# A change to a kernel

A Trainium2 kernel in Tile. Each change is traced through the code before it is run; then its result is given, and at the end why.

## The inputs

From the reference program:

~~~python
D_MODEL = 1024
BATCH = 1
SEQ = 256
DEPTH = 2
SSD_D_INNER = D_MODEL
SSD_HEADDIM = 64
SSD_HEADS = SSD_D_INNER // SSD_HEADDIM
SSD_GROUPS = 2
SSD_HPG = SSD_HEADS // SSD_GROUPS
SSD_STATE = 128
SSD_CONV = 4
SSD_CHUNK = 128
SSD_CONV_DIM = SSD_D_INNER + 2 * SSD_GROUPS * SSD_STATE
RET_HEADS = 4
RET_QK_DIM = 128
RET_HEAD_V = D_MODEL // RET_HEADS
RET_CHUNK = 128
ROPE_BASE = 10000.0
ATT_Q_HEADS = 16
ATT_KV_HEADS = 2
ATT_GROUP = ATT_Q_HEADS // ATT_KV_HEADS
ATT_HEAD_DIM = D_MODEL // ATT_Q_HEADS
WINDOW = 128
ATT_BLOCK = 128
REL_BUCKETS = 32
REL_MAX_EXACT = REL_BUCKETS // 2
REL_MAX_DIST = 128
N_BRANCH = 3
BRANCH_WIDTH = D_MODEL
D_FF = 2816
EPS = 1e-6
NEG = -1e30
IN_WIDTH = sum(IN_SPLIT_SIZES)
kernel_name = "hybrid_ssd_retention_swa_macaron"
~~~

The reference program's inputs, by name, type and shape:

~~~text
x: float32 [1, 256, 1024]
ffn1_pre_g: float32 [2, 1024]
ffn1_post_g: float32 [2, 1024]
w_ffn1_in: float32 [2, 1024, 5632]
w_ffn1_out: float32 [2, 2816, 1024]
mix_pre_g: float32 [2, 1024]
mix_post_g: float32 [2, 1024]
w_in: float32 [2, 1024, 10000]
conv_w: float32 [2, 4, 1536]
conv_b: float32 [2, 1536]
dt_bias: float32 [2, 16]
a_log: float32 [2, 16]
d_skip: float32 [2, 16]
ssd_norm_g: float32 [2, 1024]
ret_gn_g: float32 [2, 1024]
attn_sinks: float32 [2, 16]
rel_bias: float32 [32, 16]
b_gate: float32 [2, 3072]
w_branch: float32 [2, 3, 1024, 1024]
w_out: float32 [2, 1024, 1024]
ffn2_pre_g: float32 [2, 1024]
ffn2_post_g: float32 [2, 1024]
w_ffn2_in: float32 [2, 1024, 5632]
w_ffn2_out: float32 [2, 2816, 1024]
~~~

## The kernel

This version passes the check below. Parts that the changes do not touch are left out, as marked.

~~~python
import math
from contextlib import ExitStack
import numpy as np
import concourse.bass as bass
import concourse.tile as tile
from concourse import mybir
F32 = mybir.dt.float32
R = mybir.dt.float32r
AF = mybir.ActivationFunctionType
ALU = mybir.AluOpType
AX = mybir.AxisListType
P = 128
T = 256
NT = 2
D = 1024
DEPTH = 2
DFF = 2816
EPS = 1e-6
NEG = -1e30
KD = D // P
KF = DFF // P
NFC = DFF // 256
AK0, DT0, AQ0, RQ0, RK0 = 6672, 2560, 5648, 2576, 3088
RV0, RG0, XBC0, Z0, GATE0 = 3600, 4624, 1024, 0, 6928
WIN_COLS = [AQ0, AQ0 + 512, RQ0, RK0, RV0, RV0 + 512, XBC0, XBC0 + 512, XBC0 + 1024,
            RG0, RG0 + 512, GATE0 + 2 * D, GATE0 + 2 * D + 512, Z0, Z0 + 512,
            GATE0 + D, GATE0 + D + 512, GATE0, GATE0 + 512]
N4, N2, N1 = 17, 11, 6
class Trunk:
    def __init__(self, ctx, tc, A, last=None):
        self.tc, self.nc, self.A = tc, tc.nc, A
        pool = lambda name, bufs, **k: ctx.enter_context(tc.tile_pool(name=name, bufs=bufs, **k))
        self.const = pool("const", 1)
        self.big = pool("big", 1)
        self.rawp = pool("raw", 4)
        self.hlp = pool("hl", 8)
        self.gp = pool("gain", 3)
        self.sm = pool("small", 3)
        self.dram = pool("dram", 1, space=bass.MemoryType.DRAM)
        self.acc = pool("acc", 5, space=bass.MemoryType.PSUM)
        self.pst = pool("pst", 3, space=bass.MemoryType.PSUM)
        self.gens = []
    def t4(self, shape, dtype=F32, name="t4"):
        return self.big.tile([P] + shape, dtype, tag="t4", name=name, bufs=N4)
    def t2(self, shape, dtype=F32, name="t2"):
        return self.big.tile([P] + shape, dtype, tag="t2", name=name, bufs=N2)
    def t1(self, shape, dtype=F32, name="t1"):
        return self.big.tile([P] + shape, dtype, tag="t1", name=name, bufs=N1)
    def split(self, hi, lo, src):
        nc = self.nc
        nc.scalar.copy(out=hi, in_=src)
        nc.vector.tensor_tensor(out=lo, in0=src, in1=hi.bitcast(F32), op=ALU.subtract)
    def units(self, w_ap, u, width=512):
        nc = self.nc
        out = []
        for h in range(2):
            raw = self.rawp.tile([P, 2, width], F32, tag="raw", name="raw")
            nc.sync.dma_start(out=raw, in_=w_ap[2 * u + h].rearrange("p (k n) -> p k n", k=2))
            hl = self.hlp.tile([P, 2, 2, width], R, tag="hl", name="hl")
            self.split(hl[:, 0], hl[:, 1], raw)
            out += [(hl[:, 0, k], hl[:, 1, k]) for k in range(2)]
        return out
    def mm3(self, ps, xh, xl, wh, wl, start, stop):
        mm = self.nc.tensor.matmul
        mm(ps, xh, wl, start=start, stop=False)
        mm(ps, xh, wh, start=False, stop=False)
        mm(ps, xl, wh, start=False, stop=stop)
    def gemm(self, xT, t, slots, width=512):
        ps = self.acc.tile([P, 512], F32, tag="acc", name="acc")
        n = len(slots)
        ts = slice(t * P, t * P + P)
        for k, (wh, wl) in enumerate(slots):
            x = xT[k // 2]
            self.mm3(ps[:, :width], x[:, k % 2, 0, ts], x[:, k % 2, 1, ts], wh, wl, k == 0, k == n - 1)
        return ps
    def gain(self, name, l, off=0):
        g = self.gp.tile([P, D], F32, tag="gain", name="gain")
        self.nc.gpsimd.dma_start(out=g, in_=self.A[name][l, off:off + D].partition_broadcast(P))
        return g
    def small(self, n=1, name="s"):
        return self.sm.tile([P, n], F32, tag=f"sm{n}_{name}", name=name)
    def rstd(self, ss, eps):
        nc = self.nc
        v = self.small(1, "v")
        nc.vector.scalar_tensor_tensor(out=v, in0=ss[:, 0:1], scalar=eps, in1=ss[:, 1:2],
                                       op0=ALU.add, op1=ALU.add)
        r = self.small(1, "r")
        nc.gpsimd.tensor_tensor(out=r, in0=v, in1=self.mhalf, op=ALU.pow)
        return r
    def sumsq(self, parts, scale):
        ss = self.small(2, "ss")
        for i, p in enumerate(parts):
            j = self.t2([512], name="junk")
            self.nc.scalar.activation(out=j, in_=p, func=AF.Square, scale=scale, accum_out=ss[:, i:i + 1])
        return ss
    def transposed(self, dst, src, t):
        nc = self.nc
        ts = slice(t * P, t * P + P)
        n = src.shape[-1] // P
        for q in range(0, n, 4):
            m = min(4, n - q)
            ps = self.pst.tile([P, 4, P], F32, tag="pst", name="pT")
            for j in range(m):
                nc.tensor.transpose(ps[:, j], src[:, (q + j) * P:(q + j + 1) * P], self.ident)
            for j in range(0, m, 2):
                d = dst[(q + j) // 2]
                self.split(d[:, :, 0, ts], d[:, :, 1, ts], ps[:, j:j + 2])
    def new_T(self, n, name):
        return [self.t4([2, 2, T], R, name) for _ in range(n)]
    def prenorm(self, xT, t, g):
        nc = self.nc
        x = self.x
        r = self.rstd(self.sumsq([x[:, t, 0:512], x[:, t, 512:1024]], 1.0 / 32), EPS)
        xn = self.t4([D], name="xn")
        for i in range(2):
            s = slice(512 * i, 512 * i + 512)
            nc.vector.scalar_tensor_tensor(out=xn[:, s], in0=x[:, t, s], scalar=r, in1=g[:, s],
                                           op0=ALU.mult, op1=ALU.mult)
        self.transposed(xT, xn, t)
    def postnorm(self, t, ps, g, scale, eps):
        nc = self.nc
        x = self.x
        r = self.rstd(self.sumsq(ps, scale / 32), eps)
        tmp = self.t4([D], name="pn")
        for i in range(2):
            s = slice(512 * i, 512 * i + 512)
            nc.vector.scalar_tensor_tensor(out=tmp[:, s], in0=ps[i], scalar=r, in1=g[:, s],
                                           op0=ALU.mult, op1=ALU.mult)
            nc.vector.tensor_tensor(out=x[:, t, s], in0=x[:, t, s], in1=tmp[:, s], op=ALU.add)
    def pump(self, n=1):
        for _ in range(n):
            for g in list(self.gens):
                r = next(g, "done")
                if r == "done":
                    self.gens.remove(g)
                if r != "wait":
                    break
    def finish(self, g):
        for r in g:
            assert r != "wait"
        if g in self.gens:
            self.gens.remove(g)
    def copy(self, out, in_):
        self.flip = not getattr(self, "flip", False)
        if self.flip:
            self.nc.scalar.copy(out=out, in_=in_)
        else:
            self.nc.vector.tensor_copy(out=out, in_=in_)
    def pbank(self, dtype=F32):
        return self.pst.tile([P, 4, P], dtype, tag="pst", name="pb")
    def setup(self):
        nc, A = self.nc, self.A
        self.x = self.const.tile([P, NT, D], F32, name="x")
        for t in range(NT):
            nc.sync.dma_start(out=self.x[:, t], in_=A["x"][0, t * P:t * P + P])
        self.identr = self.const.tile([P, P], R, name="identr")
        ng = self.t1([P], name="ng")
        nc.gpsimd.dma_start(out=ng, in_=A["c_ident"])
        nc.vector.tensor_copy(out=self.identr, in_=ng)
        self.ident = self.identr.bitcast(F32)
        self.mhalf = self.const.tile([P, 1], F32, name="mhalf")
        nc.gpsimd.memset(self.mhalf, -0.5)
        ld = lambda n, shape: self.const_load(n, shape)
        self.triur = self.const.tile([P, P], R, name="triur")
        ng = self.t1([P], name="ng")
        nc.gpsimd.dma_start(out=ng, in_=A["c_triu"])
        nc.vector.tensor_copy(out=self.triur, in_=ng)
        self.triu = self.triur.bitcast(F32)
        self.ones = self.const.tile([P, 1], F32, name="ones")
        nc.gpsimd.memset(self.ones, 1.0)
        self.dmat = ld("c_dmat", [4, P])
        self.xi = ld("c_xi", [4, P])
        self.zeta = ld("c_zeta", [4])
        self.rope = ld("c_rope", [NT, 3, 64])
        self.revr = self.const.tile([P, P], R, name="revr")
        ng = self.t1([P], name="ng")
        nc.gpsimd.dma_start(out=ng, in_=A["c_rev"])
        nc.vector.tensor_copy(out=self.revr, in_=ng)
        self.negm = self.const.tile([P, P], R, name="negm")
        ng = self.t1([P], name="ng")
        nc.gpsimd.dma_start(out=ng, in_=A["c_negmask"])
        nc.vector.tensor_copy(out=self.negm, in_=ng)
        oh = self.t4([384], name="oh")
        nc.gpsimd.dma_start(out=oh[:32], in_=A["c_onehot"])
        rb = self.small(16, "rb")
        nc.gpsimd.dma_start(out=rb[:32], in_=A["rel_bias"])
        nr = self.t4([384], name="nr")
        nc.gpsimd.dma_start(out=nr[:16], in_=A["c_negrow"])
        ps = self.pst.tile([P, 512], F32, tag="pst", name="pb")
        nc.tensor.matmul(ps[:16, :384], rb[:32], oh[:32], start=True, stop=True)
        rows = self.t4([384], name="rows")
        nc.vector.tensor_tensor(out=rows[:16], in0=ps[:16, :384], in1=nr[:16], op=ALU.add)
        self.rows = self.dram.tile([16, 384], F32, name="rows")
        nc.gpsimd.dma_start(out=self.rows, in_=rows[:16])
    def const_load(self, n, shape):
        t = self.const.tile([P] + shape, F32, name=n)
        self.nc.gpsimd.dma_start(out=t, in_=self.A[n])
        return t
    def ffn(self, i, l):
        nc, A = self.nc, self.A
        gpre, gpost = self.gain(f"ffn{i}_pre_g", l), self.gain(f"ffn{i}_post_g", l)
        xT = self.new_T(4, "xT")
        for t in range(NT):
            self.prenorm(xT, t, gpre)
        hT = []
        for c in range(NFC):
            slots = self.units(A[f"w_ffn{i}_in"][l], 2 * c) + self.units(A[f"w_ffn{i}_in"][l], 2 * c + 1)
            d = self.new_T(1, "hT")
            hT += d
            for t in range(NT):
                ps = self.gemm(xT, t, slots)
                sl = self.t1([256], name="sl")
                nc.scalar.activation(out=sl, in_=ps[:, 0:256], func=AF.Silu)
                h = self.t1([256], name="h")
                nc.vector.tensor_tensor(out=h, in0=sl, in1=ps[:, 256:512], op=ALU.mult)
                self.transposed(d, h, t)
        slots = []
        for u in range(11):
            slots += self.units(A[f"w_ffn{i}_out"][l], u)
        y = {}
        for n in range(2):
            for t in range(NT):
                y[t, n] = self.gemm(hT, t, slots[n * KF:n * KF + KF])
                if n:
                    self.postnorm(t, [y[t, 0], y[t, 1]], gpost, 2.0, 4 * EPS)
    def bias_tile(self, h0):
        b = self.t4([4, 256], name="bias")
        src = bass.AP(self.rows.tensor, self.rows.offset + 384 * h0, [[1, P], [384, 4], [1, 256]])
        self.nc.gpsimd.dma_start(out=b, in_=src)
        return b
    def att_kv(self, t, ps):
        nc, S = self.nc, self.S
# ... lines 233 to 242 left out
        nc.scalar.copy(out=vn, in_=ps[:, P:2 * P])
        pT = self.pbank()
# ... lines 245 to 251 left out
        self.copy(S["av"][:, 1 - t], pv[:, 0])
    def att_q(self, g, t, ps):
        nc, S = self.nc, self.S
        ps = ps.rearrange("p (h d) -> p h d", h=8)
        qn = self.t4([8, 2, 64], R, "qn")
        nc.scalar.activation(out=qn[:, :, 0], in_=ps, func=AF.Copy, scale=0.125)
        nc.vector.scalar_tensor_tensor(out=qn[:, :, 1], in0=ps, scalar=0.125, in1=qn[:, :, 0].bitcast(F32),
                                       op0=ALU.mult, op1=ALU.subtract)
        q = self.t4([8, P], R, "qT")
        for h in range(0, 8, 4):
            pT = self.pbank(R)
            for j in range(4):
                nc.tensor.transpose(pT[:, j], qn[:, h + j].rearrange("p o d -> p (o d)"), self.identr)
            self.copy(q[:, h:h + 4], pT.bitcast(F32))
        S[f"aq{g}{t}"] = q
    def att(self):
        nc, S = self.nc, self.S
        while "aq00" not in S:
            yield "wait"
        kT, vt = S["kT"], S["av"]
        o = [self.t4([16, 64], name="oatt") for t in range(NT)]
        for g in range(2):
            while f"aq{g}1" not in S:
                yield "wait"
            qT = [S.pop(f"aq{g}{t}") for t in range(NT)]
            for hb in range(0, 8, 4):
                h0 = 8 * g + hb
                bias = self.bias_tile(h0)
                for t in range(NT):
                    w = P + t * P
                    ks = slice(T - w, T)
                    vo = 1 - t
                    s = self.t4([4, 256], name="s")[:, :, :w]
                    mx = self.small(4, "mx")
                    for j in range(0, 4, 2):
                        pS = self.pst.tile([P, 2, 256], F32, tag="pst", name="pS")
                        for i in range(2):
                            for hl in range(2):
                                nc.tensor.matmul(pS[:, i, :w], qT[t][:, hb + j + i], kT[:, g, hl, ks],
                                                 start=hl == 0, stop=hl == 1)
                        for i in range(2):
                            nc.vector.tensor_tensor_reduce(
                                out=s[:, j + i], in0=pS[:, i, :w], in1=bias[:, j + i, :w], scale=1.0,
                                scalar=self.sink[:, h0 + j + i:h0 + j + i + 1], op0=ALU.add, op1=ALU.max,
                                accum_out=mx[:, j + i:j + i + 1])
                        yield
                    nm = self.small(4, "nm")
                    nc.vector.tensor_scalar(out=nm, in0=mx, scalar1=-1.0, scalar2=None, op0=ALU.mult)
                    dn = self.small(4, "dn")
                    nc.vector.tensor_tensor(out=dn, in0=self.sink[:, h0:h0 + 4], in1=nm, op=ALU.add)
                    nc.scalar.activation(out=dn, in_=dn, func=AF.Exp)
                    l = self.small(4, "l")
                    for j in range(4):
                        nc.scalar.activation(out=s[:, j], in_=s[:, j], func=AF.Exp, bias=nm[:, j:j + 1],
                                             accum_out=l[:, j:j + 1])
                    nc.vector.tensor_tensor(out=l, in0=l, in1=dn, op=ALU.add)
                    rl = self.small(4, "rl")
                    nc.vector.reciprocal(out=rl, in_=l)
                    yield
                    pT = []
                    for b in range(t + 1):
                        pp = self.pbank()
                        for j in range(4):
                            nc.tensor.transpose(pp[:, j], s[:, j, b * P:b * P + P], self.ident)
                        pt = self.t2([4, P], name="pT")
                        self.copy(pt, pp)
                        pT.append(pt)
                    yield
                    po = self.pst.tile([P, 4, 64], F32, tag="pst", name="po")
                    for j in range(4):
                        for b in range(t + 1):
                            nc.tensor.matmul(po[:, j], pT[b][:, j], vt[:, vo + b, 64 * g:64 * g + 64],
                                             start=b == 0, stop=b == t)
                    nc.vector.tensor_tensor(out=o[t][:, h0:h0 + 4], in0=po,
                                            in1=rl.unsqueeze(2).to_broadcast([P, 4, 64]), op=ALU.mult)
                    yield
        for t in range(NT):
            S[f"y2{t}"] = o[t].rearrange("p h d -> p (h d)")
    def rotate(self, key, t, ps):
        nc, S = self.nc, self.S
        ps = ps.rearrange("p (h o d) -> p h o d", h=4, o=2)
        a = self.t2([4, 2, 64], name="ra")
        b = self.t2([4, 2, 64], name="rb")
        cs = self.rope[:, t]
        nc.vector.tensor_tensor(out=a, in0=ps, in1=cs[:, 0].unsqueeze(1).unsqueeze(1).to_broadcast([P, 4, 2, 64]),
                                op=ALU.mult)
        for o in range(2):
            nc.vector.tensor_tensor(out=b[:, :, o], in0=ps[:, :, 1 - o],
                                    in1=cs[:, 1 + o].unsqueeze(1).to_broadcast([P, 4, 64]), op=ALU.mult)
        nc.vector.tensor_tensor(out=a, in0=a, in1=b, op=ALU.add)
        a = a.rearrange("p h o d -> p h (o d)")
        pT = self.pbank()
        for h in range(4):
            nc.tensor.transpose(pT[:, h], a[:, h], self.ident)
        q = S[f"{key}{t}"] = self.t2([4, P], name=key)
        self.copy(q, pT)
        if key == "rq" and t == 1:
            S["qx"] = self.t2([4, P], name="qx")
            nc.vector.tensor_tensor(out=S["qx"], in0=q, in1=self.xi, op=ALU.mult)
        if key == "rk" and t == 0:
            S["kz"] = self.t2([4, P], name="kz")
            nc.vector.tensor_tensor(out=S["kz"], in0=a, in1=self.zeta.unsqueeze(2).to_broadcast([P, 4, P]),
                                    op=ALU.mult)
    def ret(self):
        nc, S = self.nc, self.S
        while "rk1" not in S:
            yield "wait"
        pm = []
        for t in range(NT):
# ... lines 361 to 368 left out
        while "rv11" not in S:
            yield "wait"
        v = [S["rv0"], S["rv1"]]
        kz, qx = S["kz"], S["qx"]
        kv = self.t4([4, 256], name="kv")
        for h in range(0, 4, 2):
            pk = self.pst.tile([P, 2, 256], F32, tag="pst", name="pk")
# ... lines 376 to 380 left out
        for t in range(NT):
            y = self.t4([D], name="yret")
            for n in range(2):
                while f"rg{n}{t}" not in S:
                    yield "wait"
                g = S.pop(f"rg{n}{t}")
                po = self.pst.tile([P, 2, 256], F32, tag="pst", name="po")
# ... lines 388 to 412 left out
            S[f"y1{t}"] = y
    def silu2(self, ps, dtype=F32, name="gz"):
        nc = self.nc
        g = self.t2([512], name=name)
        nc.scalar.activation(out=g, in_=ps, func=AF.Tanh, scale=0.5)
        nc.vector.scalar_tensor_tensor(out=g, in0=g, scalar=1.0, in1=ps, op0=ALU.add, op1=ALU.mult)
        return g
    def ssd_dt(self):
        nc, S = self.nc, self.S
        x = S["dt"]
        sm = lambda n: self.sm.tile([P, NT, 16], F32, tag="dt_" + n, bufs=1, name=n)
# ... lines 424 to 428 left out
        nc.vector.reciprocal(out=d, in_=d)
# ... lines 430 to 441 left out
        dah = self.sm.tile([P, 2, NT, 16], R, tag="dah", bufs=1, name="dah")
        self.split(dah[:, 0], dah[:, 1], da)
        pc = self.pst.tile([P, 512], F32, tag="pst", name="pc")
# ... lines 445 to 454 left out
    def conv(self, i, ps):
        nc, S = self.nc, self.S
        for j in range(2):
            b = 2 * i + j
            if b % 4 == 0:
                c4 = self.t4([4, T], name="xc")
                S.setdefault("blk", []).extend(c4[:, n] for n in range(4))
            p = ps[:, j]
            w = self.cw[:, b]
            a = self.t1([T], name="ca")
            nc.scalar.activation(out=a, in_=p, func=AF.Identity, bias=w[:, 4:5], scale=w[:, 3:4])
            for d in (1, 2, 3):
                nc.vector.scalar_tensor_tensor(out=a[:, d:], in0=p[:, :T - d], scalar=w[:, 3 - d:4 - d],
                                               in1=a[:, d:], op0=ALU.mult, op1=ALU.add)
            th = self.t1([T], name="th")
            nc.scalar.activation(out=th, in_=a, func=AF.Tanh)
            nc.vector.scalar_tensor_tensor(out=S["blk"][b], in0=th, scalar=1.0, in1=a, op0=ALU.add, op1=ALU.mult)
        S[f"xbc{i}"] = True
    def ssd(self):
        nc, S = self.nc, self.S
        while "dt" not in S:
            yield "wait"
        dt, dah, nacs, eo, dx = self.ssd_dt()
        yield
        while "xbc5" not in S:
            yield "wait"
        blk = S["blk"]
        xdt = [self.t4([16, 64], name="xdt") for t in range(NT)]
        xsd = [self.t4([16, 64], name="xsd") for t in range(NT)]
        for t in range(NT):
            for q in range(2):
                pp = self.pst.tile([P, 8, 64], F32, tag="pst", name="px")
# ... lines 487 to 495 left out
        B, C = blk[8:10], blk[10:12]
        bn = self.t1([2, P], name="bn")
        pp = self.pbank()
# ... lines 499 to 502 left out
        pp = self.pbank()
# ... lines 504 to 512 left out
        for g in range(2):
            ps = self.pst.tile([P, 512], F32, tag="pst", name="pp")
# ... lines 515 to 518 left out
        for t in range(NT):
            y = xsd[t].rearrange("p h d -> p (h d)")
            for g in range(2):
                L = self.t4([8, P], name="L")
# ... lines 523 to 536 left out
                py = self.pst.tile([P, 8, 64], F32, tag="pst", name="py")
# ... lines 538 to 541 left out
                if t:
                    po = self.pst.tile([P, 8, 64], F32, tag="pst", name="po")
# ... lines 544 to 550 left out
                while f"z{g}{t}" not in S:
                    yield "wait"
                ys = y[:, 512 * g:512 * g + 512]
                nc.vector.tensor_tensor(out=ys, in0=ys, in1=S.pop(f"z{g}{t}"), op=ALU.mult)
# ... lines 555 to 562 left out
    def mixer_consts(self, l):
        nc, A = self.nc, self.A
        c = lambda n, w: self.sm.tile([P] + w, F32, tag="mc_" + n, bufs=1, name=n)
        bc = lambda ap: ap.partition_broadcast(P)
        self.sink, self.ea, self.dsk, self.dtb = (c(n, [16]) for n in ("sink", "ea", "dsk", "dtb"))
        for t, n in ((self.sink, "attn_sinks"), (self.ea, "a_log"), (self.dsk, "d_skip"), (self.dtb, "dt_bias")):
            nc.gpsimd.dma_start(out=t, in_=bc(A[n][l]))
        nc.scalar.activation(out=self.ea, in_=self.ea, func=AF.Exp)
        self.cw = c("cw", [12, 5])
        nc.gpsimd.dma_start(out=self.cw, in_=A["w_conv"][l])
        nc.vector.tensor_scalar(out=self.cw, in0=self.cw, scalar1=0.5, scalar2=None, op0=ALU.mult)
    def mix(self, l):
        nc, A = self.nc, self.A
        self.mixer_consts(l)
        gpre, gret = self.gain("mix_pre_g", l), self.gain("ret_gn_g", l)
        self.gssd = self.gain("ssd_norm_g", l)
        S = self.S = {}
        xT = self.new_T(4, "xT")
        for t in range(NT):
            self.prenorm(xT, t, gpre)
        att, ret, ssd = self.att(), self.ret(), self.ssd()
        self.gens = [att, ret, ssd]
        W = lambda i: self.units(A["w_main"][l], 2 * i) + self.units(A["w_main"][l], 2 * i + 1)
        dtt = self.sm.tile([P, NT, 16], F32, tag="dt_x", bufs=1, name="dtx")
        slots = self.units(A["w_kvdt"][l], 0, 272) + self.units(A["w_kvdt"][l], 1, 272)
        for t in range(NT):
            ps = self.gemm(xT, t, slots, 272)
            nc.vector.tensor_tensor(out=dtt[:, t], in0=ps[:, 256:272], in1=self.dtb, op=ALU.add)
            self.att_kv(t, ps)
        S["dt"] = dtt
        self.pump(2)
        ci = 0
        for key in ("aq0", "aq1", "rq", "rk", "rv0", "rv1"):
            slots = W(ci)
            ci += 1
            for t in range(NT):
                ps = self.gemm(xT, t, slots)
                if key[:2] == "aq":
                    self.att_q(int(key[2]), t, ps)
                elif key[:2] == "rv":
                    n = int(key[2])
                    if n == 0:
                        S[f"rv{t}"] = self.t4([D], name="rv")
                    self.copy(S[f"rv{t}"][:, 512 * n:512 * n + 512], ps)
                    S[f"rv{n}{t}"] = True
                else:
                    self.rotate(key, t, ps)
                self.pump(NPUMP)
        for c in range(3):
            slots = W(ci)
            ci += 1
            for b in range(2):
                ps = self.acc.tile([P, 2, T], F32, tag="acc", name="xbc")
                for j in range(2):
                    cs = slice((2 * b + j) * P, (2 * b + j) * P + P)
                    for k, (wh, wl) in enumerate(slots):
                        x = xT[k // 2]
                        self.nc.tensor.matmul(ps[:, j], wl[:, cs], x[:, k % 2, 0], start=k == 0, stop=False)
                        self.nc.tensor.matmul(ps[:, j], wh[:, cs], x[:, k % 2, 0], start=False, stop=False)
                        self.nc.tensor.matmul(ps[:, j], wh[:, cs], x[:, k % 2, 1], start=False, stop=k == KD - 1)
                self.conv(2 * c + b, ps)
                self.pump(NPUMP)
        for n in range(2):
            slots = W(ci)
            ci += 1
            for t in range(NT):
                g = self.silu2(self.gemm(xT, t, slots))
                nc.vector.tensor_tensor(out=g, in0=g, in1=gret[:, 512 * n:512 * n + 512], op=ALU.mult)
                S[f"rg{n}{t}"] = g
                self.pump(NPUMP)
        acc = [self.t4([D], name="ysum") for t in range(NT)]
        for m, gen in ((2, att), (1, ret), (0, ssd)):
            if m == 1:
                for n in range(2):
                    slots = W(ci)
                    ci += 1
                    for t in range(NT):
                        S[f"z{n}{t}"] = self.silu2(self.gemm(xT, t, slots))
                        self.pump(NPUMP)
            bg = self.gain("b_gate", l, m * D)
            gate = {}
            for n in range(2):
                slots = W(ci)
                ci += 1
                for t in range(NT):
                    ps = self.gemm(xT, t, slots)
                    g = self.t2([512], name="gate")
                    nc.vector.tensor_tensor(out=g, in0=ps, in1=bg[:, 512 * n:512 * n + 512], op=ALU.add)
                    nc.scalar.activation(out=g, in_=g, func=AF.Tanh, scale=0.5)
                    gate[t, n] = g
                    self.pump(NPUMP)
            self.finish(gen)
            yT = self.new_T(4, "yT")
            for t in range(NT):
                self.transposed(yT, S[f"y{m}{t}"], t)
            slots = []
            for u in range(4):
                slots += self.units(A["w_branch"][l], 4 * m + u)
            for t in range(NT):
                for n in range(2):
                    ps = self.gemm(yT, t, slots[8 * n:8 * n + 8])
                    a = acc[t][:, 512 * n:512 * n + 512]
                    if m == 2:
                        nc.vector.scalar_tensor_tensor(out=a, in0=gate[t, n], scalar=1.0, in1=ps,
                                                       op0=ALU.add, op1=ALU.mult)
                    else:
                        g = gate[t, n]
                        nc.vector.scalar_tensor_tensor(out=g, in0=g, scalar=1.0, in1=ps,
                                                       op0=ALU.add, op1=ALU.mult)
                        nc.vector.tensor_tensor(out=a, in0=a, in1=g, op=ALU.add)
                    self.pump(NPUMP)
                if m == 0:
                    if t == 0:
                        ysT = self.new_T(4, "ysT")
                    self.transposed(ysT, acc[t], t)
        gpost = self.gain("mix_post_g", l)
        slots = []
        for u in range(4):
            slots += self.units(A["w_out"][l], u)
        for t in range(NT):
            y = [self.gemm(ysT, t, slots[8 * n:8 * n + 8]) for n in range(2)]
            self.postnorm(t, y, gpost, 1.0, 4 * EPS)
NPUMP = 2
def trunk(ctx, tc, A, stop=99):
    k = Trunk(ctx, tc, A)
    k.setup()
    n = 0
    for l in range(DEPTH):
        for f in (lambda: k.ffn(1, l), lambda: k.mix(l), lambda: k.ffn(2, l)):
            if n < stop:
                f()
            n += 1
    for t in range(NT):
        tc.nc.sync.dma_start(out=A["out"][0, t * P:t * P + P], in_=k.x[:, t])
def host(inputs):
    f = {n: np.asarray(v) for n, v in inputs.items()}
    out = {}
    def pack(w, width):
        return np.ascontiguousarray(w.reshape(DEPTH, -1, 2, P, width).transpose(0, 1, 3, 2, 4)).reshape(
            DEPTH, -1, P, 2 * width)
    for i in (1, 2):
# ... lines 704 to 752 left out
def kernel(**inputs):
    import concourse.bacc as bacc
    from concourse.bass_utils import run_bass_kernel_spmd
    arrays = host(inputs)
    nc = bacc.Bacc("TRN2", target_bir_lowering=False, num_devices=1)
    A = {n: nc.dram_tensor(n, a.shape, mybir.dt.from_np(a.dtype), kind="ExternalInput").ap()
         for n, a in arrays.items()}
    A["out"] = nc.dram_tensor("out", (1, T, D), F32, kind="ExternalOutput").ap()
    with tile.TileContext(nc) as tc:
        with ExitStack() as ctx:
            trunk(ctx, tc, A)
    return run_bass_kernel_spmd(nc, [arrays], core_ids=[0]).results[0]["out"]
~~~

## The check

Each version is built for the chip and then run in the instruction-level simulator with its race detector on. The run must end, and the outputs must be finite and agree with the reference within bounds. A version can fail by a data race, a semaphore race, a deadlock, NaN or inf, wrong values, a read of memory that it has not written, or a refusal by the build. The simulator fills memory that was never written with NaN and refuses most reads of bytes that still belong to an earlier tile. Tile gives a tile its slot at its first write; tiles of one tag take their slots in the order in which the code first writes them, while other ready work may be reordered; a deadlock over slots is found when the kernel is built. The race detector takes semaphore waits and drains, with what follows from them, as order. Queue order serves between TensorE's matmuls and transposes, except in the row-tile case below; on another engine it does not order a compute instruction's write after an earlier compute instruction's read, whatever the distance. It also counts as data races, when nothing orders them, two engines on one PSUM bank and 32-partition quadrant, reads included; two matmuls from different row tiles of one tiling mode into one bank and quadrant; and two Pool instructions in which different Q7 cores both read or both write the same 16 partitions, the cores being counted from each operand's start partition. A wait on an engine's compute instruction covers its earlier compute instructions. Most reads of SBUF or PSUM bytes last written under another tensor's name are refused, padding included.

## Change 1, to the kernel above

~~~diff
--- before.py
+++ after.py
@@ -25,7 +25,7 @@
 WIN_COLS = [AQ0, AQ0 + 512, RQ0, RK0, RV0, RV0 + 512, XBC0, XBC0 + 512, XBC0 + 1024,
             RG0, RG0 + 512, GATE0 + 2 * D, GATE0 + 2 * D + 512, Z0, Z0 + 512,
             GATE0 + D, GATE0 + D + 512, GATE0, GATE0 + 512]
-N4, N2, N1 = 17, 11, 6
+N4, N2, N1 = 17, 10, 6
 class Trunk:
     def __init__(self, ctx, tc, A, last=None):
         self.tc, self.nc, self.A = tc, tc.nc, A
@@ -90,7 +90,7 @@
     def sumsq(self, parts, scale):
         ss = self.small(2, "ss")
         for i, p in enumerate(parts):
-            j = self.t2([512], name="junk")
+            j = self.big.tile([P, 512], mybir.dt.bfloat16, tag="junk", bufs=1, name="junk")
             self.nc.scalar.activation(out=j, in_=p, func=AF.Square, scale=scale, accum_out=ss[:, i:i + 1])
         return ss
     def transposed(self, dst, src, t):
@@ -117,24 +117,25 @@
             nc.vector.scalar_tensor_tensor(out=xn[:, s], in0=x[:, t, s], scalar=r, in1=g[:, s],
                                            op0=ALU.mult, op1=ALU.mult)
         self.transposed(xT, xn, t)
-    def postnorm(self, t, ps, g, scale, eps):
+    def postnorm(self, t, ps, g, scale, eps, out=False):
         nc = self.nc
         x = self.x
+        yg = []
+        for i in range(2):
+            y = self.t2([512], name="yg")
+            nc.vector.tensor_tensor(out=y, in0=ps[i], in1=g[:, 512 * i:512 * i + 512], op=ALU.mult)
+            yg.append(y)
         r = self.rstd(self.sumsq(ps, scale / 32), eps)
-        tmp = self.t4([D], name="pn")
         for i in range(2):
             s = slice(512 * i, 512 * i + 512)
-            nc.vector.scalar_tensor_tensor(out=tmp[:, s], in0=ps[i], scalar=r, in1=g[:, s],
-                                           op0=ALU.mult, op1=ALU.mult)
-            nc.vector.tensor_tensor(out=x[:, t, s], in0=x[:, t, s], in1=tmp[:, s], op=ALU.add)
-    def pump(self, n=1):
-        for _ in range(n):
-            for g in list(self.gens):
-                r = next(g, "done")
-                if r == "done":
-                    self.gens.remove(g)
-                if r != "wait":
-                    break
+            nc.vector.scalar_tensor_tensor(out=x[:, t, s], in0=yg[i], scalar=r, in1=x[:, t, s],
+                                           op0=ALU.mult, op1=ALU.add)
+            if out:
+                nc.sync.dma_start(out=self.A["out"][0, t * P:t * P + P, s], in_=x[:, t, s])
+    def pump(self):
+        for g in list(self.gens):
+            if next(g, "done") == "done":
+                self.gens.remove(g)
     def finish(self, g):
         for r in g:
             assert r != "wait"
@@ -150,16 +151,22 @@
         return self.pst.tile([P, 4, P], dtype, tag="pst", name="pb")
     def setup(self):
         nc, A = self.nc, self.A
+        self.ready = False
         self.x = self.const.tile([P, NT, D], F32, name="x")
         for t in range(NT):
-            nc.sync.dma_start(out=self.x[:, t], in_=A["x"][0, t * P:t * P + P])
+            for i in range(2):
+                s = slice(512 * i, 512 * i + 512)
+                nc.sync.dma_start(out=self.x[:, t, s], in_=A["x"][0, t * P:t * P + P, s])
+        self.mhalf = self.const.tile([P, 1], F32, name="mhalf")
+        nc.gpsimd.memset(self.mhalf, -0.5)
         self.identr = self.const.tile([P, P], R, name="identr")
         ng = self.t1([P], name="ng")
         nc.gpsimd.dma_start(out=ng, in_=A["c_ident"])
         nc.vector.tensor_copy(out=self.identr, in_=ng)
         self.ident = self.identr.bitcast(F32)
-        self.mhalf = self.const.tile([P, 1], F32, name="mhalf")
-        nc.gpsimd.memset(self.mhalf, -0.5)
+    def tables(self):
+        nc, A = self.nc, self.A
+        self.ready = True
         ld = lambda n, shape: self.const_load(n, shape)
         self.triur = self.const.tile([P, P], R, name="triur")
         ng = self.t1([P], name="ng")
@@ -196,33 +203,43 @@
         t = self.const.tile([P] + shape, F32, name=n)
         self.nc.gpsimd.dma_start(out=t, in_=self.A[n])
         return t
-    def ffn(self, i, l):
+    def begin(self, gname, l):
+        g = self.gain(gname, l)
+        xT = self.new_T(4, "xT")
+        return xT, lambda t: self.prenorm(xT, t, g)
+    def ffn_out_slots(self, i, l):
+        return sum((self.units(self.A[f"w_ffn{i}_out"][l], u) for u in range(11)), [])
+    def close(self, order, gemm, gpost, scale, nxt):
+        y = {}
+        for n, t in order:
+            y[t, n] = gemm(n, t)
+            if n:
+                self.postnorm(t, [y[t, 0], y[t, 1]], gpost, scale, 4 * EPS, nxt is None)
+                if nxt:
+                    nxt(t)
+    def ffn(self, i, l, xT, nxt):
         nc, A = self.nc, self.A
-        gpre, gpost = self.gain(f"ffn{i}_pre_g", l), self.gain(f"ffn{i}_post_g", l)
-        xT = self.new_T(4, "xT")
-        for t in range(NT):
-            self.prenorm(xT, t, gpre)
-        hT = []
-        for c in range(NFC):
-            slots = self.units(A[f"w_ffn{i}_in"][l], 2 * c) + self.units(A[f"w_ffn{i}_in"][l], 2 * c + 1)
-            d = self.new_T(1, "hT")
-            hT += d
-            for t in range(NT):
-                ps = self.gemm(xT, t, slots)
-                sl = self.t1([256], name="sl")
-                nc.scalar.activation(out=sl, in_=ps[:, 0:256], func=AF.Silu)
-                h = self.t1([256], name="h")
-                nc.vector.tensor_tensor(out=h, in0=sl, in1=ps[:, 256:512], op=ALU.mult)
-                self.transposed(d, h, t)
-        slots = []
-        for u in range(11):
-            slots += self.units(A[f"w_ffn{i}_out"][l], u)
-        y = {}
-        for n in range(2):
-            for t in range(NT):
-                y[t, n] = self.gemm(hT, t, slots[n * KF:n * KF + KF])
-                if n:
-                    self.postnorm(t, [y[t, 0], y[t, 1]], gpost, 2.0, 4 * EPS)
+        gpost = self.gain(f"ffn{i}_post_g", l)
+        w = A[f"w_ffn{i}_in"][l]
+        hT, slots = [], {}
+        order = [(0, 0), (1, 0), (0, 1), (1, 1)] + [(c, t) for c in range(2, NFC) for t in range(NT)]
+        for c, t in order:
+            if c not in slots:
+                slots[c] = self.units(w, 2 * c) + self.units(w, 2 * c + 1)
+                hT += self.new_T(1, "hT")
+            ps = self.gemm(xT, t, slots[c])
+            sl = self.t1([256], name="sl")
+            nc.scalar.activation(out=sl, in_=ps[:, 0:256], func=AF.Silu)
+            h = self.t1([256], name="h")
+            nc.vector.tensor_tensor(out=h, in0=sl, in1=ps[:, 256:512], op=ALU.mult)
+            self.transposed(hT[c:c + 1], h, t)
+            if (c, t) == (2, 1) and not self.ready:
+                self.tables()
+        slots = self.ffn_out_slots(i, l)
+        nxT, nx = nxt() if nxt else (None, None)
+        self.close([(0, 0), (0, 1), (1, 0), (1, 1)],
+                   lambda n, t: self.gemm(hT, t, slots[n * KF:n * KF + KF]), gpost, 2.0, nx)
+        return nxT
     def bias_tile(self, h0):
         b = self.t4([4, 256], name="bias")
         src = bass.AP(self.rows.tensor, self.rows.offset + 384 * h0, [[1, P], [384, 4], [1, 256]])
@@ -264,67 +281,66 @@
                 nc.tensor.transpose(pT[:, j], qn[:, h + j].rearrange("p o d -> p (o d)"), self.identr)
             self.copy(q[:, h:h + 4], pT.bitcast(F32))
         S[f"aq{g}{t}"] = q
-    def att(self):
+    def att(self, g):
         nc, S = self.nc, self.S
-        while "aq00" not in S:
+        while f"aq{g}1" not in S:
             yield "wait"
         kT, vt = S["kT"], S["av"]
-        o = [self.t4([16, 64], name="oatt") for t in range(NT)]
-        for g in range(2):
-            while f"aq{g}1" not in S:
-                yield "wait"
-            qT = [S.pop(f"aq{g}{t}") for t in range(NT)]
-            for hb in range(0, 8, 4):
-                h0 = 8 * g + hb
-                bias = self.bias_tile(h0)
-                for t in range(NT):
-                    w = P + t * P
-                    ks = slice(T - w, T)
-                    vo = 1 - t
-                    s = self.t4([4, 256], name="s")[:, :, :w]
-                    mx = self.small(4, "mx")
-                    for j in range(0, 4, 2):
-                        pS = self.pst.tile([P, 2, 256], F32, tag="pst", name="pS")
-                        for i in range(2):
-                            for hl in range(2):
-                                nc.tensor.matmul(pS[:, i, :w], qT[t][:, hb + j + i], kT[:, g, hl, ks],
-                                                 start=hl == 0, stop=hl == 1)
-                        for i in range(2):
-                            nc.vector.tensor_tensor_reduce(
-                                out=s[:, j + i], in0=pS[:, i, :w], in1=bias[:, j + i, :w], scale=1.0,
-                                scalar=self.sink[:, h0 + j + i:h0 + j + i + 1], op0=ALU.add, op1=ALU.max,
-                                accum_out=mx[:, j + i:j + i + 1])
-                        yield
-                    nm = self.small(4, "nm")
-                    nc.vector.tensor_scalar(out=nm, in0=mx, scalar1=-1.0, scalar2=None, op0=ALU.mult)
-                    dn = self.small(4, "dn")
-                    nc.vector.tensor_tensor(out=dn, in0=self.sink[:, h0:h0 + 4], in1=nm, op=ALU.add)
-                    nc.scalar.activation(out=dn, in_=dn, func=AF.Exp)
-                    l = self.small(4, "l")
+        if g == 0:
+            S["o"] = [self.t4([16, 64], name="oatt") for t in range(NT)]
+        o = S["o"]
+        qT = [S.pop(f"aq{g}{t}") for t in range(NT)]
+        for hb in range(0, 8, 4):
+            h0 = 8 * g + hb
+            bias = self.bias_tile(h0)
+            for t in range(NT):
+                w = P + t * P
+                ks = slice(T - w, T)
+                vo = 1 - t
+                s = self.t4([4, 256], name="s")[:, :, :w]
+                mx = self.small(4, "mx")
+                for j in range(0, 4, 2):
+                    pS = self.pst.tile([P, 2, 256], F32, tag="pst", name="pS")
+                    for i in range(2):
+                        for hl in range(2):
+                            nc.tensor.matmul(pS[:, i, :w], qT[t][:, hb + j + i], kT[:, g, hl, ks],
+                                             start=hl == 0, stop=hl == 1)
+                    for i in range(2):
+                        nc.vector.tensor_tensor_reduce(
+                            out=s[:, j + i], in0=pS[:, i, :w], in1=bias[:, j + i, :w], scale=1.0,
+                            scalar=self.sink[:, h0 + j + i:h0 + j + i + 1], op0=ALU.add, op1=ALU.max,
+                            accum_out=mx[:, j + i:j + i + 1])
+                yield
+                nm = self.small(4, "nm")
+                nc.vector.tensor_scalar(out=nm, in0=mx, scalar1=-1.0, scalar2=None, op0=ALU.mult)
+                dn = self.small(4, "dn")
+                nc.vector.tensor_tensor(out=dn, in0=self.sink[:, h0:h0 + 4], in1=nm, op=ALU.add)
+                nc.scalar.activation(out=dn, in_=dn, func=AF.Exp)
+                l = self.small(4, "l")
+                for j in range(4):
+                    nc.scalar.activation(out=s[:, j], in_=s[:, j], func=AF.Exp, bias=nm[:, j:j + 1],
+                                         accum_out=l[:, j:j + 1])
+                nc.vector.tensor_tensor(out=l, in0=l, in1=dn, op=ALU.add)
+                rl = self.small(4, "rl")
+                nc.vector.reciprocal(out=rl, in_=l)
+                yield
+                pT = []
+                for b in range(t + 1):
+                    pp = self.pbank()
                     for j in range(4):
-                        nc.scalar.activation(out=s[:, j], in_=s[:, j], func=AF.Exp, bias=nm[:, j:j + 1],
-                                             accum_out=l[:, j:j + 1])
-                    nc.vector.tensor_tensor(out=l, in0=l, in1=dn, op=ALU.add)
-                    rl = self.small(4, "rl")
-                    nc.vector.reciprocal(out=rl, in_=l)
-                    yield
-                    pT = []
+                        nc.tensor.transpose(pp[:, j], s[:, j, b * P:b * P + P], self.ident)
+                    pt = self.t2([4, P], name="pT")
+                    self.copy(pt, pp)
+                    pT.append(pt)
+                yield
+                po = self.pst.tile([P, 4, 64], F32, tag="pst", name="po")
+                for j in range(4):
                     for b in range(t + 1):
-                        pp = self.pbank()
-                        for j in range(4):
-                            nc.tensor.transpose(pp[:, j], s[:, j, b * P:b * P + P], self.ident)
-                        pt = self.t2([4, P], name="pT")
-                        self.copy(pt, pp)
-                        pT.append(pt)
-                    yield
-                    po = self.pst.tile([P, 4, 64], F32, tag="pst", name="po")
-                    for j in range(4):
-                        for b in range(t + 1):
-                            nc.tensor.matmul(po[:, j], pT[b][:, j], vt[:, vo + b, 64 * g:64 * g + 64],
-                                             start=b == 0, stop=b == t)
-                    nc.vector.tensor_tensor(out=o[t][:, h0:h0 + 4], in0=po,
-                                            in1=rl.unsqueeze(2).to_broadcast([P, 4, 64]), op=ALU.mult)
-                    yield
+                        nc.tensor.matmul(po[:, j], pT[b][:, j], vt[:, vo + b, 64 * g:64 * g + 64],
+                                         start=b == 0, stop=b == t)
+                nc.vector.tensor_tensor(out=o[t][:, h0:h0 + 4], in0=po,
+                                        in1=rl.unsqueeze(2).to_broadcast([P, 4, 64]), op=ALU.mult)
+                yield
         for t in range(NT):
             S[f"y2{t}"] = o[t].rearrange("p h d -> p (h d)")
     def rotate(self, key, t, ps):
@@ -571,43 +587,51 @@
         self.cw = c("cw", [12, 5])
         nc.gpsimd.dma_start(out=self.cw, in_=A["w_conv"][l])
         nc.vector.tensor_scalar(out=self.cw, in0=self.cw, scalar1=0.5, scalar2=None, op0=ALU.mult)
-    def mix(self, l):
+    def mix(self, l, xT, nxt):
         nc, A = self.nc, self.A
         self.mixer_consts(l)
-        gpre, gret = self.gain("mix_pre_g", l), self.gain("ret_gn_g", l)
+        gret = self.gain("ret_gn_g", l)
         self.gssd = self.gain("ssd_norm_g", l)
         S = self.S = {}
-        xT = self.new_T(4, "xT")
-        for t in range(NT):
-            self.prenorm(xT, t, gpre)
-        att, ret, ssd = self.att(), self.ret(), self.ssd()
-        self.gens = [att, ret, ssd]
+        att, ret, ssd = [self.att(g) for g in range(2)], [self.ret()], [self.ssd()]
+        self.gens = att + ret + ssd
         W = lambda i: self.units(A["w_main"][l], 2 * i) + self.units(A["w_main"][l], 2 * i + 1)
-        dtt = self.sm.tile([P, NT, 16], F32, tag="dt_x", bufs=1, name="dtx")
-        slots = self.units(A["w_kvdt"][l], 0, 272) + self.units(A["w_kvdt"][l], 1, 272)
-        for t in range(NT):
-            ps = self.gemm(xT, t, slots, 272)
-            nc.vector.tensor_tensor(out=dtt[:, t], in0=ps[:, 256:272], in1=self.dtb, op=ALU.add)
+        S["dt"] = self.sm.tile([P, NT, 16], F32, tag="dt_x", bufs=1, name="dtx")
+        skv = self.units(A["w_kvdt"][l], 0, 272) + self.units(A["w_kvdt"][l], 1, 272)
+        def kvdt(t):
+            ps = self.gemm(xT, t, skv, 272)
+            nc.vector.tensor_tensor(out=S["dt"][:, t], in0=ps[:, 256:272], in1=self.dtb, op=ALU.add)
             self.att_kv(t, ps)
-        S["dt"] = dtt
-        self.pump(2)
-        ci = 0
-        for key in ("aq0", "aq1", "rq", "rk", "rv0", "rv1"):
+        def main(key, t, slots):
+            ps = self.gemm(xT, t, slots)
+            n = int(key[2]) if len(key) > 2 else 0
+            if key[:2] == "aq":
+                self.att_q(n, t, ps)
+            elif key[:2] == "rv":
+                if n == 0:
+                    S[f"rv{t}"] = self.t4([D], name="rv")
+                self.copy(S[f"rv{t}"][:, 512 * n:512 * n + 512], ps)
+                S[f"rv{n}{t}"] = True
+            elif key[:2] == "rg":
+                g = self.silu2(ps)
+                nc.vector.tensor_tensor(out=g, in0=g, in1=gret[:, 512 * n:512 * n + 512], op=ALU.mult)
+                S[f"rg{n}{t}"] = g
+            elif key[0] == "z":
+                S[f"z{key[1]}{t}"] = self.silu2(ps)
+            else:
+                self.rotate(key, t, ps)
+            self.pump()
+        kvdt(0)
+        s0 = W(0)
+        main("aq0", 0, s0)
+        kvdt(1)
+        main("aq0", 1, s0)
+        ci = 1
+        for key in ("aq1", "rq", "rk", "rv0", "rv1"):
             slots = W(ci)
             ci += 1
             for t in range(NT):
-                ps = self.gemm(xT, t, slots)
-                if key[:2] == "aq":
-                    self.att_q(int(key[2]), t, ps)
-                elif key[:2] == "rv":
-                    n = int(key[2])
-                    if n == 0:
-                        S[f"rv{t}"] = self.t4([D], name="rv")
-                    self.copy(S[f"rv{t}"][:, 512 * n:512 * n + 512], ps)
-                    S[f"rv{n}{t}"] = True
-                else:
-                    self.rotate(key, t, ps)
-                self.pump(NPUMP)
+                main(key, t, slots)
         for c in range(3):
             slots = W(ci)
             ci += 1
@@ -617,28 +641,22 @@
                     cs = slice((2 * b + j) * P, (2 * b + j) * P + P)
                     for k, (wh, wl) in enumerate(slots):
                         x = xT[k // 2]
-                        self.nc.tensor.matmul(ps[:, j], wl[:, cs], x[:, k % 2, 0], start=k == 0, stop=False)
-                        self.nc.tensor.matmul(ps[:, j], wh[:, cs], x[:, k % 2, 0], start=False, stop=False)
-                        self.nc.tensor.matmul(ps[:, j], wh[:, cs], x[:, k % 2, 1], start=False, stop=k == KD - 1)
+                        self.mm3(ps[:, j], wh[:, cs], wl[:, cs], x[:, k % 2, 0], x[:, k % 2, 1], k == 0, k == KD - 1)
                 self.conv(2 * c + b, ps)
-                self.pump(NPUMP)
-        for n in range(2):
+                self.pump()
+        for key in ("rg0", "rg1"):
             slots = W(ci)
             ci += 1
             for t in range(NT):
-                g = self.silu2(self.gemm(xT, t, slots))
-                nc.vector.tensor_tensor(out=g, in0=g, in1=gret[:, 512 * n:512 * n + 512], op=ALU.mult)
-                S[f"rg{n}{t}"] = g
-                self.pump(NPUMP)
+                main(key, t, slots)
         acc = [self.t4([D], name="ysum") for t in range(NT)]
-        for m, gen in ((2, att), (1, ret), (0, ssd)):
+        for m, gens in ((2, att), (1, ret), (0, ssd)):
             if m == 1:
-                for n in range(2):
+                for key in ("z0", "z1"):
                     slots = W(ci)
                     ci += 1
                     for t in range(NT):
-                        S[f"z{n}{t}"] = self.silu2(self.gemm(xT, t, slots))
-                        self.pump(NPUMP)
+                        main(key, t, slots)
             bg = self.gain("b_gate", l, m * D)
             gate = {}
             for n in range(2):
@@ -650,50 +668,52 @@
                     nc.vector.tensor_tensor(out=g, in0=ps, in1=bg[:, 512 * n:512 * n + 512], op=ALU.add)
                     nc.scalar.activation(out=g, in_=g, func=AF.Tanh, scale=0.5)
                     gate[t, n] = g
-                    self.pump(NPUMP)
-            self.finish(gen)
+                    self.pump()
+            for g in gens:
+                self.finish(g)
             yT = self.new_T(4, "yT")
             for t in range(NT):
                 self.transposed(yT, S[f"y{m}{t}"], t)
-            slots = []
-            for u in range(4):
-                slots += self.units(A["w_branch"][l], 4 * m + u)
-            for t in range(NT):
-                for n in range(2):
-                    ps = self.gemm(yT, t, slots[8 * n:8 * n + 8])
-                    a = acc[t][:, 512 * n:512 * n + 512]
-                    if m == 2:
-                        nc.vector.scalar_tensor_tensor(out=a, in0=gate[t, n], scalar=1.0, in1=ps,
-                                                       op0=ALU.add, op1=ALU.mult)
-                    else:
-                        g = gate[t, n]
-                        nc.vector.scalar_tensor_tensor(out=g, in0=g, scalar=1.0, in1=ps,
-                                                       op0=ALU.add, op1=ALU.mult)
-                        nc.vector.tensor_tensor(out=a, in0=a, in1=g, op=ALU.add)
-                    self.pump(NPUMP)
-                if m == 0:
-                    if t == 0:
-                        ysT = self.new_T(4, "ysT")
+            slots = sum((self.units(A["w_branch"][l], 4 * m + u) for u in range(4)), [])
+            if m == 0:
+                ysT = self.new_T(4, "ysT")
+            order = [(n, t) for n in range(2) for t in range(NT)]
+            if m == 0:
+                order = [(n, t) for t in range(NT) for n in range(2)]
+            for n, t in order:
+                ps = self.gemm(yT, t, slots[8 * n:8 * n + 8])
+                a = acc[t][:, 512 * n:512 * n + 512]
+                g = gate[t, n]
+                if m == 2:
+                    nc.vector.scalar_tensor_tensor(out=a, in0=g, scalar=1.0, in1=ps, op0=ALU.add, op1=ALU.mult)
+                else:
+                    nc.vector.scalar_tensor_tensor(out=g, in0=g, scalar=1.0, in1=ps, op0=ALU.add, op1=ALU.mult)
+                    nc.vector.tensor_tensor(out=a, in0=a, in1=g, op=ALU.add)
+                self.pump()
+                if m == 0 and n == 1:
                     self.transposed(ysT, acc[t], t)
         gpost = self.gain("mix_post_g", l)
-        slots = []
-        for u in range(4):
-            slots += self.units(A["w_out"][l], u)
-        for t in range(NT):
-            y = [self.gemm(ysT, t, slots[8 * n:8 * n + 8]) for n in range(2)]
-            self.postnorm(t, y, gpost, 1.0, 4 * EPS)
-NPUMP = 2
+        slots = sum((self.units(A["w_out"][l], u) for u in range(4)), [])
+        nxT, nx = nxt() if nxt else (None, None)
+        self.close([(0, 0), (1, 0), (0, 1), (1, 1)],
+                   lambda n, t: self.gemm(ysT, t, slots[8 * n:8 * n + 8]), gpost, 1.0, nx)
+        return nxT
 def trunk(ctx, tc, A, stop=99):
     k = Trunk(ctx, tc, A)
     k.setup()
-    n = 0
+    xT, nx = k.begin("ffn1_pre_g", 0)
+    for t in range(NT):
+        nx(t)
+    phases = []
     for l in range(DEPTH):
-        for f in (lambda: k.ffn(1, l), lambda: k.mix(l), lambda: k.ffn(2, l)):
-            if n < stop:
-                f()
-            n += 1
-    for t in range(NT):
-        tc.nc.sync.dma_start(out=A["out"][0, t * P:t * P + P], in_=k.x[:, t])
+        phases += [(lambda l=l, **a: k.ffn(1, l, **a), "ffn1_pre_g", l), (lambda l=l, **a: k.mix(l, **a), "mix_pre_g", l),
+                   (lambda l=l, **a: k.ffn(2, l, **a), "ffn2_pre_g", l)]
+    phases = phases[:stop]
+    for n, (f, _, _) in enumerate(phases):
+        nxt = None
+        if n + 1 < len(phases):
+            nxt = lambda n=n: k.begin(*phases[n + 1][1:])
+        xT = f(xT=xT, nxt=nxt)
 def host(inputs):
     f = {n: np.asarray(v) for n, v in inputs.items()}
     out = {}
@@ -758,7 +778,7 @@
     A = {n: nc.dram_tensor(n, a.shape, mybir.dt.from_np(a.dtype), kind="ExternalInput").ap()
          for n, a in arrays.items()}
     A["out"] = nc.dram_tensor("out", (1, T, D), F32, kind="ExternalOutput").ap()
-    with tile.TileContext(nc) as tc:
+    with tile.TileContext(nc, schedule_with_timeline_sim=True) as tc:
         with ExitStack() as ctx:
             trunk(ctx, tc, A)
     return run_bass_kernel_spmd(nc, [arrays], core_ids=[0]).results[0]["out"]
~~~

### Trace

1. The hunks in order, without judgement.
- `N2` goes 11 to 10, under tag `t2`.
- `sumsq`: `junk` moves from `t2` to its own bf16 tag, one slot of 1 KiB.
- `postnorm`: two `yg` tiles on `t2` replace `pn` on `t4`, with an optional output DMA.
- `pump`: every generator is stepped once per call.
- `setup` is split, and `tables()` runs inside the first `ffn`.
- `begin`, `close` and `ffn`: the next phase's prenorm moves into this phase's close, and `ffn` gets a new (c, t) order.
- `att` becomes one generator per group.
- `mix`: `kvdt` and `main` closures, a new start order, and an `S["dt"]` entry made earlier.
- The branch gemms are reordered; `trunk` chains phases; the context takes `schedule_with_timeline_sim=True`.

2. Junk. ACTIVATE writes bf16 to SBUF and accumulates into `ss[:, i:i + 1]`, an F32 tile. Nothing reads `junk`; its one slot only serialises writers. Operands are legal: the Trainium skill gives ScalarE reads of PSUM and SBUF outputs.

3. `postnorm`. `y` is written from `ps[i]` (one PSUM input) and `g` (SBUF). Then `in0=yg[i], scalar=r, in1=x[:, t, s]` gives x + r·g·ps, as before. Two `yg` are live at a time. `sumsq` on ScalarE reads the bank that VectorE also reads; Tile serialises same-bank pairs of engines. The output DMA reads `x` after its write. Closed by the printed formula.

4. `setup` and `tables`. `ident` and `mhalf`, needed by the first `prenorm`, stay in `setup`. `triu`, `rope`, `rows` and the rest are first needed in `mix`. `tables()` fires at `(c, t) == (2, 1)` of the first `ffn`, before `mix`. Closed.

5. `ffn` weight slots. Order (0,0), (1,0), (0,1), (1,1) holds chunks 0 and 1 together. Each chunk is two `units` calls of two `hl` tiles, so 4 + 4 = 8 against `hl` bufs 8. Chunk 2 waits for the gemm (0,1), which needs nothing newer. Last trip c = 10: four tiles in ring order. The output gemms keep the earlier (0,0), (0,1), (1,0), (1,1) sequence over 22 tiles. Closed.

6. `t4` at an `ffn` close: 11 `hT`, 4 `nxT`, 2 `xn` make 17 against `N4` 17. The old `xT` is last read by the (10,1) input gemm, ahead of these. `acc` holds y[0,0], y[1,0], y[0,1], y[1,1]: four of five. `gain` holds gpost and the next pre gain: two of three. Closed.

7. Generators per pump. `main` ends in `self.pump()`, one per call. att(0) passes its wait when `aq01` is in S (pump 2), makes `S["o"]`, and yields 16 times (two hb, two t, four yields each). att(1) starts at pump 4, after `S["o"]` exists. ret passes `rk1` at pump 8 and `rv11` at pump 12. `xbc5` appears before pump 18. `finish` is called on att(0), then att(1), so both groups are written before `S["y2{t}"]` is read.

8. Slots under that interleaving, `t4` near pump 14: xT 4, oatt 2, qT for t=1 of two groups 2, bias 2, rv 2, kv 1, xc 1, possibly yret 1, and a new `s`: 16. This fits 17 if the left-out lines of `ret` and `att_kv` take no `t4` tile that stays live. Those lines are omitted, so the total cannot be formed; a slot cycle is possible but not shown. The same applies to `t2` with 10 slots: `pm` is unseen.

9. The start of `mix`. The old order was: both t written into `dtt`, then `S["dt"] = dtt`, then `self.pump(2)`. The new lines are `S["dt"] = self.sm.tile([P, NT, 16], F32, tag="dt_x", bufs=1, name="dtx")`, before any write, then
`kvdt(0)` / `s0 = W(0)` / `main("aq0", 0, s0)` / `kvdt(1)`.
Question: can a generator see `S["dt"]` before t = 1 is written?

10. Run by hand in layer 0. `kvdt(0)` writes `S["dt"][:, 0]`, 16 floats per partition, and leaves `[:, 1]` unwritten. `main("aq0", 0, s0)` runs `att_q` and then `self.pump()`. In that pump, att(0) finds no `aq01` and yields "wait"; att(1) waits on `aq11`; ret waits on `rk1`. The new pump does not stop there. It steps ssd: `while "dt" not in S` is false at once because the key was set at creation. `ssd_dt()` therefore executes with `x = S["dt"]`. Only afterwards does the code reach `kvdt(1)`, whose `tensor_tensor(out=S["dt"][:, t] ...)` writes t = 1.

11. Could `ssd_dt` confine itself to t = 0 or wait? Part of its body is left out, but it is no generator in use here: it is unpacked in one call, `dt, dah, nacs, eo, dx = self.ssd_dt()`, before the first bare `yield`. Its work tiles are `[P, NT, 16]`, and the printed `self.split(dah[:, 0], dah[:, 1], da)` consumes both t. Thus everything for t = 1 is derived before `kvdt(1)` appears in the code, and the values can come only from the `x` taken in that call.

12. Could scheduling rescue it? Tile derives dependencies from traced order: a read traced before the write makes the write wait for the read. No reordering may put `kvdt(1)`'s add first. `dt_x` has one slot of its own; in layer 0 nothing has written its t = 1 half. The bytes read are never-written memory, filled with NaN by the simulator. The key guards only presence in a dict, not the write.

13. Remaining places. The conv `mm3` call passes wh as `xh` and wl as `xl`, then x high and x low as `wh`, `wl`. It yields wh·xlow, wh·xhigh, wl·xhigh: the same three products, with start and stop on first and last. The branch order changes keep each `acc` element's m = 2 write first, and for m = 0 `transposed(ysT, acc[t], t)` follows n = 1 of that t. `trunk`: the lambdas bind `l=l` and `n=n`; the last phase gets `nxt=None`, so the output DMAs are issued. No further fault.

14. Weighing. The early `S["dt"]` read is certain on every schedule, in the first `mix`. It would be met when the simulator reaches `ssd_dt`: a read of never-written bytes, which could alternatively be reported as NaN. A slot deadlock at the build would come earlier but rests on unseen lines and is not shown. The forecast is a read of unwritten memory, with NaN as the near alternative.

Verdict before the run: it reads memory that it has not written, or goes out of bounds (chance of passing: 3 in 100).

### Result

The version read memory that it had not written, or went out of bounds.

~~~text
RuntimeError: Attempt to read data for sbuf tensor dtx_1663 (id: 268) accessed memory that's partially uninitialized
~~~

## Trying a fix

Steps 9 to 12 found this fault. The message's `dtx_1663` is the `dtx` tile; "partially uninitialized" fits a tile whose t = 0 half alone was written when `ssd_dt` took it. The repair must publish `S["dt"]` only after `kvdt(1)`, leaving the interleaved start and the new pump intact.

~~~diff
--- before.py
+++ after.py
@@ -597,9 +597,9 @@
         self.gens = att + ret + ssd
         W = lambda i: self.units(A["w_main"][l], 2 * i) + self.units(A["w_main"][l], 2 * i + 1)
-        S["dt"] = self.sm.tile([P, NT, 16], F32, tag="dt_x", bufs=1, name="dtx")
+        dtt = self.sm.tile([P, NT, 16], F32, tag="dt_x", bufs=1, name="dtx")
         skv = self.units(A["w_kvdt"][l], 0, 272) + self.units(A["w_kvdt"][l], 1, 272)
         def kvdt(t):
             ps = self.gemm(xT, t, skv, 272)
-            nc.vector.tensor_tensor(out=S["dt"][:, t], in0=ps[:, 256:272], in1=self.dtb, op=ALU.add)
+            nc.vector.tensor_tensor(out=dtt[:, t], in0=ps[:, 256:272], in1=self.dtb, op=ALU.add)
             self.att_kv(t, ps)
         def main(key, t, slots):
@@ -626,4 +626,5 @@
         main("aq0", 0, s0)
         kvdt(1)
+        S["dt"] = dtt
         main("aq0", 1, s0)
         ci = 1
~~~

The first pump now finds no `dt` key, so `ssd` yields "wait". The pump after `main("aq0", 1, s0)` reads both written halves. No tile or byte is added, and `ssd_dt` moves by one pump. The other printed keys are set with no pump between key and write. What remains is a slot cycle in `t4` (17) or `t2` (10), whose use in left-out lines cannot be counted; the build had passed before this failure, which favours a pass. Chance of passing: 86 in 100.

The patched version passed the check.

The run confirms that publishing the key after `kvdt(1)` removes the early read, and that no slot cycle follows; the patched version was not run on a chip. The patch cures the fault and gives up only one earlier pump of `ssd`. The forecast's "set with no pump between key and write" is false: `S["rv0"]`, `S["rv1"]`, `S["blk"]` and `S["o"]` precede writes across pumps. Later keys or generator order protect them, so none needs mending.

## Why change 1 failed

The deciding rule comes from the code: presence in a dict is no evidence of a write. Before the change, `S["dt"] = dtt` stood after both trips and before `self.pump(2)`. The old pump also went past "wait" and would have reached `ssd`, so the new pump rule is not the cause. A chip would compute dt for the second half of the sequence from leftover SBUF bytes, so it would be harmed (not run).

The trace in hindsight. Step 10 decided it; steps 11 and 12 close the ways out, step 11 leaning on the left-out body of `ssd_dt`.

Step 8 miscounts, though its two qT are right. At pump 14 att(0), started at pump 2, takes its 13th step and writes a new `s`; att(1), started at pump 4, is at its 11th, in its second `hb` at t = 0, and still holds the `s` that this step transposes, so two `s` are live, not one. The `yret` that the step allows for has no slot yet, since `ret` waits for `rg00` before any write to it. The two slips cancel, so the tiles it lists still come to 16. The step rested on the left-out lines of `ret` and `att_kv`. Its slot-cycle doubt is settled: the failing version was built and reached the simulator, and the patched version, with the same tags and pump calls, has no deadlock.

To carry over. When generators are gated on a dict key and a change moves the key's assignment or adds a pump between partial writes, check that every read which the key lets through comes in the code after the writes that it needs: set the key after them, or gate the read on a later key or on the order in which the generators are finished.
